# A change to a kernel

A Trainium2 kernel in raw Bass. Each change is traced through the code before it is run; then its result is given, and at the end why.

## The inputs

From the reference program:

~~~python
D_MODEL = 1024
BATCH = 1
SEQ = 512
DEPTH = 2
PLE_DIM = 256
D_FF = 2816
ROPE_THETA = 10000.0
EPS = 1e-6
NEG = -1e30
Q_BLOCK = 128
S5_WIDTH = 512
S5_GROUP = 16
S5_GROUPS = S5_WIDTH // S5_GROUP
S5_STATE = 64
NSA_HEADS = 8
NSA_KV_HEADS = 2
NSA_GQA = NSA_HEADS // NSA_KV_HEADS
NSA_HEAD_DIM = 64
CMP_LEN = 32
CMP_STRIDE = 16
SEL_BLOCK = 64
SEL_TOP = 16
WINDOW = 512
FORCE_BONUS = 1000.0
NSA_Q = NSA_HEADS * NSA_HEAD_DIM
NSA_KV = NSA_KV_HEADS * NSA_HEAD_DIM
EVEN_SIZES = (S5_WIDTH, NSA_Q, NSA_KV, NSA_KV, NSA_KV, NSA_KV, NSA_KV, NSA_KV, 3 * NSA_HEADS)
EVEN_IN = sum(EVEN_SIZES)
EVEN_MIX = S5_WIDTH + NSA_Q
MLA_HEADS = 16
MLA_LATENT = 256
MLA_ROPE = 32
MLA_V_DIM = 64
IDX_HEADS = 8
IDX_DIM = 64
DSA_TOP = 256
ODD_SIZES = (MLA_HEADS * MLA_LATENT, MLA_HEADS * MLA_ROPE, MLA_LATENT, MLA_ROPE, IDX_HEADS * IDX_DIM, IDX_DIM, IDX_HEADS)
ODD_IN = sum(ODD_SIZES)
ODD_MIX = MLA_HEADS * MLA_V_DIM
kernel_name = "hybrid_s5_nsa_dsa_macaron_trunk"
~~~

The reference program's inputs, by name, type and shape:

~~~text
x: float32 [1, 512, 1024]
p: float32 [2, 1, 512, 256]
norm_g: float32 [2, 8, 1024]
ffn1_w_in: float32 [2, 1024, 5632]
ffn1_w_out: float32 [2, 2816, 1024]
ffn2_w_in: float32 [2, 1024, 5632]
ffn2_w_out: float32 [2, 2816, 1024]
ple_w_gate: float32 [2, 1024, 1024]
ple_w_proj: float32 [2, 256, 1024]
ev_w_in: float32 [1, 1024, 1816]
ev_w_out: float32 [1, 1024, 1024]
s5_a_re: float32 [1, 32, 64]
s5_a_im: float32 [1, 32, 64]
s5_b_re: float32 [1, 32, 64, 16]
s5_b_im: float32 [1, 32, 64, 16]
s5_c_re: float32 [1, 32, 16, 64]
s5_c_im: float32 [1, 32, 16, 64]
s5_log_dt: float32 [1, 32]
s5_d: float32 [1, 512]
s5_w_glu: float32 [1, 512, 512]
nsa_pe_k: float32 [1, 32, 64]
nsa_pe_v: float32 [1, 32, 64]
nsa_wk1: float32 [1, 2048, 64]
nsa_wk2: float32 [1, 64, 64]
nsa_wv1: float32 [1, 2048, 64]
nsa_wv2: float32 [1, 64, 64]
od_w_in: float32 [1, 1024, 5480]
od_kv_norm: float32 [1, 256]
od_w_uv: float32 [1, 16, 256, 64]
od_w_out: float32 [1, 1024, 1024]
~~~

## The kernel

This version passes the check below. Parts that the changes do not touch are left out, as marked.

~~~python
from contextlib import ExitStack, contextmanager
import numpy as np
import concourse.bass as bass
from concourse import mybir
F32 = mybir.dt.float32
F32R = mybir.dt.float32r
BF16 = mybir.dt.bfloat16
ALU = mybir.AluOpType
ACT = mybir.ActivationFunctionType
AX = mybir.AxisListType
P = 128
T = 512
D = 1024
DC = D // P
FF = 2816
FC = FF // P
# ... lines 17 to 20 left out
BANKS = 4
TT = T // P
NEG = -1e30
HD = 64
STATES = 64
PAIRS = 16
# ... lines 27 to 36 left out
CMP = 31
CMP_STRIDE = 16
CMP_LEN = 32
# ... lines 40 to 44 left out
STOP = None
def plan_of(stop):
    steps = []
    for layer in range(2):
        g = 8 * layer
        steps += [("norm_in", g), ("ffn", 2 * layer), ("norm_out", g + 1, 0.5), ("mark", f"h{layer}a"),
                  ("norm_in", g + 2), ("even", 0) if layer == 0 else ("odd", 0), ("norm_out", g + 3, 1.0),
                  ("mark", f"h{layer}b"),
                  ("norm_in", g + 4), ("ffn", 2 * layer + 1), ("norm_out", g + 5, 0.5), ("mark", f"h{layer}c"),
                  ("norm_in", g + 6), ("ple", layer), ("norm_out", g + 7, 1.0), ("mark", f"h{layer}d")]
# ... lines 55 to 58 left out
    def __init__(self, engine, semaphore, start=0):
        self.engine, self.semaphore, self.n, self.local = engine, semaphore, start, 0
    def by(self, instruction, k=1):
        instruction.then_inc(self.semaphore, k)
        self.n, self.local = self.n + k, self.local + k
        return self
    def past(self, k=1):
        self.n, self.local = self.n + k, self.local + k
        return self
    def wait(self, back=0):
        self.engine.wait_ge(self.semaphore, self.n - back)
        return self
@contextmanager
def looped(engine, trips, per, unit=None, units=0, out=None, outs=0):
# ... lines 73 to 88 left out
class Feed:
# ... lines 90 to 93 left out
    def arrivals(self):
        n = 16 * (self.u // SLOTS + 1)
        return n if self.it is None else self.it * (16 * self.per // SLOTS) + n
# ... lines 97 to 104 left out
UNITS = {"ffn": 2 * FC + FO * DC, "even": 12 + 3 + 2 + DC, "odd": 12 + 2 + 2 * 16 + DC, "ple": DC + 2}
def trunk(nc, ap):
    plan = plan_of(STOP)
    n_units = sum(UNITS.get(step[0], 0) for step in plan) + (4 if STOP and STOP[-1] != "d" else 0)
    with ExitStack() as ctx:
        def sb(name, shape, dt=F32):
            return ctx.enter_context(nc.sbuf_tensor(name, shape, dt))
        def sem(name):
            return ctx.enter_context(nc.semaphore(name))
        h = sb("h", [P, DC, T])
        raw = sb("raw", [P, SLOTS, UNIT])
        w_hi = sb("w_hi", [P, SLOTS, UNIT], F32R)
        w_lo = sb("w_lo", [P, SLOTS, UNIT], F32R)
        sg = sb("sg", [P, 2, T])
        ssum = sb("ssum", [P, T])
        std = sb("std", [P, T])
        rstd = sb("rstd", [P, T])
        tmp = sb("tmp", [P, 2, T])
# ... lines 123 to 128 stand in the diff
        stat = sb("stat", [P, 3, 24])
        sq = sg
        hn_at = nc.sbuf_base
        sb("hn_region", [P, 2 * DC, T])
        arena_at = nc.sbuf_base
        ARENA = 2 * FC * T * 4
        sb("arena", [P, 2 * FC, T])
        def placed(name, offset, shape, dt=F32, base=None):
            size = 4 * int(np.prod(shape[1:])) if dt is not BF16 else 2 * int(np.prod(shape[1:]))
            assert base is not None or offset + size <= ARENA, name
            return nc.alloc_sbuf_tensor_at(name, shape, dt, offset=(arena_at if base is None else base) + offset)
        KB = 1024
        hn = (placed("hn_hi", 0, [P, DC, T], F32R, hn_at), placed("hn_lo", 16 * KB, [P, DC, T], F32R, hn_at))
        y = placed("y", 0, [P, DC, T], F32, hn_at)
        s5w = placed("s5w", 0, [P, 16, T], F32, hn_at)
        hid = (placed("hid_hi", 0, [P, FC, T], F32R), placed("hid_lo", 44 * KB, [P, FC, T], F32R))
        gate = placed("gate", 0, [P, DC, T])
        p_raw = placed("p_raw", 16 * KB, [P, 2, T])
# ... lines 147 to 149 left out
        c_all = placed("c_all", 28 * KB, [P, 4, 2, 4, P])
        z_cut = (placed("z_hi", 28 * KB, [P, 4, T], F32R), placed("z_lo", 36 * KB, [P, 4, T], F32R))
        mixed = (placed("ev_hi", 44 * KB, [P, DC, T], F32R), placed("ev_lo", 60 * KB, [P, DC, T], F32R))
        ev_rot = placed("ev_rot", 60 * KB, [P, 2, T])
        ev_turn = placed("ev_turn", 64 * KB, [P, P])
# ... lines 155 to 159 left out
        cmp_stage = small_tile("cmp_stage", [P, T])
        cmp_mask = small_tile("cmp_mask", [P, TT, P], BF16)
        row_valid = small_tile("row_valid", [P, TT])
        pe_t = small_tile("pe_t", [P, 2, CMP_LEN])
# ... lines 164 to 173 left out
        b_cur = sb("b_cur", [P, 2, P])
# ... lines 175 to 185 left out
        b_raw = b_t = s5w[:, 14:16, :]
# ... lines 187 to 198 left out
        od_rot = placed("od_rot", 56 * KB, [P, 4, T])
        od_turn = placed("od_turn", 64 * KB, [P, 2, P])
        q_idx_t = placed("q_idx", 72 * KB, [P, 4, T])
        od_work = placed("od_work", 80 * KB, [P, 4, T])
        kv_gain = sb("kv_gain", [P, 2])
        w_idx = sb("w_idx", [P, DC, IDX_HEADS])
        w_idx_cut = (sb("w_idx_hi", [P, DC, IDX_HEADS], F32R), sb("w_idx_lo", [P, DC, IDX_HEADS], F32R))
        idx_w = sb("idx_w", [P, TT - 1, IDX_HEADS])
        top8 = sb("top8", [P, 8])
        count = sb("count", [P, 2])
# ... lines 209 to 215 left out
        banks = ctx.enter_context(nc.psum_tensor("banks", [P, BANKS, T], F32))
        total = ctx.enter_context(nc.psum_tensor("total", [P, T], F32))
        xb = ctx.enter_context(nc.psum_tensor("xb", [P, 3, T], F32))
        scores = [xb[:, 0, :], xb[:, 1, :]]
# ... lines 220 to 225 stand in the diff
        w_lo_done = sem("w_lo_done")
        unit_done = sem("unit_done")
        bank_free = sem("bank_free")
        val_raw = sem("val_raw")
        val_hi = sem("val_hi")
        val_cut = sem("val_cut")
        hid_hi_done = sem("hid_hi_done")
        hid_done = sem("hid_done")
# ... lines 234 to 242 left out
        dve_step = sem("dve_step")
# ... lines 244 to 279 left out
        EVEN_ROPED = [4, 5, 6, 7, 8, 10, 11]
        def dsa_items():
            return [(qt + 1, j, qt, 0) for j in range(4) for qt in range(TT)]
        def nsa_items():
# ... lines 284 to 296 stand in the diff
        def _(sp):
            for buf, name in CONSTS:
                sp.dma_start(buf, ap[name]).then_inc(consts_in, 16)
# ... lines 300 to 311 left out
            ups = sum(DC for s in plan if s[0] == "norm_out")
# ... lines 313 to 317 left out
        def _(pe):
            raise_first(pe, "pe")
            free, totals = Steps(pe, bank_free), Steps(pe, total_step)
            done, feed = Steps(pe, unit_done), Steps(pe, w_lo_done)
            h_squares, added = Steps(pe, h_squared), Steps(pe, y_added)
            stds, vals, hids = Steps(pe, std_done), Steps(pe, val_cut), Steps(pe, hid_done)
# ... lines 324 to 326 left out
            def passes(dst, a, b, first, last):
                for n, (s, m) in enumerate(((0, 0), (0, 1), (1, 0))):
                    ins = nc.tensor.matmul(dst, a[s], b[m], start=(first and n == 0), stop=(last and n == 2))
                return ins
            def take_unit():
                feed.past().wait()
                slot = unit.slot()
                unit.next()
                return w_hi[:, slot, :], w_lo[:, slot, :]
            def next_bank():
# ... lines 337 to 355 stand in the diff
                if totals.n:
                    stds.past().wait()
# ... lines 358 to 361 left out
            def norm_out():
                added.past(DC).wait()
# ... lines 364 to 382 stand in the diff
                    for o in range(4):
                        bank = next_bank()
                        for k in range(2):
                            ins = passes(banks[:, bank, :], cut(w, slice(None), slice(k * T + o * P, k * T + (o + 1) * P)),
                                         cut(p_cut, slice(None), k, slice(None)), k == 0, k == 1)
                    done.by(ins)
# ... lines 389 to 399 left out
            def s5_inputs():
                pe.wait_ge(dve_asks, 4)
                for c in range(2):
                    for q in range(4):
                        last = nc.tensor.transpose(xb[:, c, q * P:(q + 1) * P], b_bar[:, c, q * P:(q + 1) * P], ident[:, :])
                small.by(last)
                taken.past().wait()
            def s5_drive(j):
# ... lines 408 to 411 left out
                for c in range(2):
                    last = nc.tensor.matmul(banks[:, c, :], b_cur[rows, c, :], u_cur[rows, :], start=True, stop=True,
                                            tile_position=(32 * j, 0))
                bus.by(last)
            def s5_output(j):
# ... lines 417 to 419 left out
                for c in range(2):
                    last = nc.tensor.matmul(banks[:, 3, :], c_cur[:, c, j, :], xs[c], start=(j == 0 and c == 0),
                                            stop=(j == 3 and c == 1))
                pairs.by(last)
                if j == 3:
                    s5ys.past()
            def compress():
                pe.wait_ge(stage_in, 16 * len(EVEN_FIRST))
                for b in range(2):
                    pe.wait_ge(blk_done, b + 1)
                    for l in range(CMP_LEN):
                        last = nc.tensor.matmul(xb[:, b, 0:CMP], w1[b][:, l, :], blk[b][:, l, :],
                                                start=(l == 0), stop=(l == CMP_LEN - 1))
                    small.by(last)
# ... lines 434 to 444 left out
            def attention_item(n, items, value, probs):
                if 0 <= n - 1 < len(items):
# ... lines 447 to 450 left out
                    for b in range(w):
                        last = nc.tensor.transpose(flipped[m % 2][:, b * P:(b + 1) * P], probs[:, m % 2, b * P:(b + 1) * P],
                                                   ident[:, :])
                    flips.by(last)
# ... lines 455 to 458 left out
            def nsa_and_s5():
                items = nsa_items()
                with looped(pe, 4, {scored: 24, exped: 24, probd: 24, flips: 24, fliptaken: 24, pvs: 24,
                                    qs: 1, vals: 1, curs: 1, bus: 4, states: 4, pairs: 4, s5ys: 1}) as j:
                    qs.past().wait()
                    def score(n):
# ... lines 465 to 470 left out
                        mask = cmp_mask[:, qt, :] if br == 0 else causal_b[:, :]
                        scored.by(nc.tensor.matmul(dst[:, (w - 1) * P:w * P], ident_b[:, :], mask, start=False, stop=True))
                    def value(m):
                        w, half, qt, br = items[m]
                        cols = slice(HD * half, HD * half + HD)
                        if half == 0 and qt == 0 and br == 0:
                            vals.wait()
                        for b in range(w):
                            v = v_cmp[:, cols] if br == 0 else v_tm[:, b, (br - 1) * P + cols.start:(br - 1) * P + cols.stop]
                            last = nc.tensor.matmul(banks[cols, 2, qt * P:(qt + 1) * P], v,
                                                    s5w[:, 12 + m % 2, b * P:(b + 1) * P], start=(br == 0),
                                                    stop=(br == 2 and b == w - 1), tile_position=(0, HD * half))
                        pvs.by(last)
                    scores_of(0, items, score)
                    for n in range(len(items) + 2):
# ... lines 486 to 488 left out
                            s5_drive(n // 6)
                        if n % 6 == 1 and n > 6:
# ... lines 491 to 501 stand in the diff
                        turn(roped_chunks.index(r), turner_of(r))
                    if c in roped_chunks:
                        seen.append(c)
                all_taken()
                r = seen.pop()
# ... lines 507 to 513 stand in the diff
                    w = take_unit()
                    for t in range(TT):
                        for k in range(kn):
                            ins = passes(banks[:, tiles[t], 0:TM],
                                         cut(hn, slice(None), 3 * part + k, slice(t * P, (t + 1) * P)),
                                         cut(w, slice(None), slice(k * TM, (k + 1) * TM)),
                                         part == 0 and k == 0, part == 2 and k == kn - 1)
                    done.by(ins)
# ... lines 522 to 526 left out
                vals.past(4).wait()
                pe.wait_ge(s5_y_taken, s5ys.n)
                for _ in range(2):
                    w = take_unit()
                    for o in range(2):
                        bank = next_bank()
                        for k in range(4):
                            ins = passes(banks[:, bank, :], cut(w, slice(None), slice((2 * k + o) * P, (2 * k + o + 1) * P)),
                                         cut(z_cut, slice(None), k, slice(None)), k == 0, k == 3)
                    done.by(ins)
# ... lines 537 to 543 stand in the diff
                    for k in range(DC):
                        last = passes(xb[:, 2, 8 * t:8 * t + 8], cut(hn, slice(None), k, slice((1 + t) * P, (2 + t) * P)),
                                      cut(w_idx_cut, slice(None), k, slice(None)), k == 0, k == DC - 1)
                small.by(last)
# ... lines 548 to 561 left out
                vals.past(2).wait()
                for _ in range(2):
                    w = take_unit()
                    for t in range(TT):
                        bank = next_bank()
                        for k in range(2):
                            ins = passes(banks[:, bank, :], cut(c_cut, slice(None), k, slice(t * P, (t + 1) * P)),
                                         cut(w, slice(None), slice(k * T, (k + 1) * T)), k == 0, k == 1)
                    done.by(ins)
# ... lines 571 to 574 left out
                vals.wait()
                dense(DC, od_mixed)
            def dsa():
                items = dsa_items()
                with looped(pe, 4, {scored: 16, exped: 16, probd: 16, flips: 16, fliptaken: 16, pvs: 16,
                                    qs: 1, vals: 2, feed: 8, done: 8, free: 8}, unit, 8, out, 8) as it:
                    ws = {}
                    def project_part(j, part):
                        o, upper = part // 2, part % 2
                        if not upper:
                            ws[o] = take_unit()
# ... lines 586 to 588 left out
                        for k in range(4 * upper, 4 * upper + 4):
                            last = passes(banks[:, o, :], cut(ws[o], slice(None), slice(k * P, (k + 1) * P)),
                                          cut(hn, slice(None), k, slice(None)), k == 0, k == DC - 1)
                        if upper:
                            done.by(last)
                    def score_of(n):
                        w, j, qt, _ = items[n]
# ... lines 596 to 613 left out
                    def value(m):
                        w, j, qt, _ = items[m]
                        cols = slice(HD * (j % 2), HD * (j % 2) + HD)
                        if qt == 0 and j % 2 == 0:
                            if j:
                                pe.wait_ge(val_cut, vals.n - 1)
                            else:
                                vals.wait()
                            vals.past()
                        for b in range(w):
                            last = nc.tensor.matmul(banks[cols, 2 + j // 2, qt * P:(qt + 1) * P],
                                                    v_cur[:, b, HD * j:HD * j + HD], od_probs[:, 2 + m % 2, b * P:(b + 1) * P],
                                                    start=(b == 0), stop=(b == w - 1), tile_position=(0, HD * (j % 2)))
                        pvs.by(last)
                    for part in range(4):
                        project_part(0, part)
# ... lines 630 to 642 left out
            stages = {"norm_in": norm_in, "norm_out": norm_out, "ffn": ffn, "even": even, "odd": odd, "ple": ple}
            for step in plan:
                stages[step[0]]()
        @block.scalar
        def _(act):
            raise_first(act, "act")
            free, done = Steps(act, bank_free), Steps(act, unit_done)
# ... lines 650 to 656 left out
            def cut_unit():
                if unit.it is None and unit.u >= n_units:
# ... lines 659 to 663 left out
            def used(n=1, wait=True):
                for _ in range(n):
                    done.past().wait()
# ... lines 667 to 672 stand in the diff
                        act.wait_ge(x_in, 16 * DC)
                    else:
                        hs.past().wait()
                    if c >= 2:
                        act.wait_ge(total_step, totals.n + c - 1)
# ... lines 678 to 683 stand in the diff
            def norm_out(factor):
                totals.past().wait()
                col = 0 if factor == 1.0 else 1
                stds.by(nc.scalar.activation(std[:, :], total[:, :], ACT.Sqrt, bias=eps[:, col:col + 1],
# ... lines 688 to 693 left out
            def ffn():
                bank = out[0]
                with looped(act, FC // 2, {done: 4, free: 4, parts: 2, his: 4, hid_his: 2}, unit, 4) as it:
                    for k in range(2):
                        done.past().wait()
                        free.wait(2)
                        parts.by(nc.scalar.activation(sg[:, k, :], banks[:, (bank + 2 * k) % BANKS, :], ACT.Silu))
# ... lines 701 to 704 left out
                out[0] += 2 * FC
                with looped(act, 2, {done: 12, free: 4, y_squares: 4, added: 4, his: 12}, unit, 12) as it:
                    for k in range(4):
                        used(3)
# ... lines 709 to 720 stand in the diff
                out[0] += DC
                for n in range(2):
                    used()
# ... lines 724 to 729 stand in the diff
            flips, fliptaken, own = Steps(act, flip_done, 1), Steps(act, flip_taken, 1), Steps(act, act_step)
            gated, s5ys, scored = Steps(act, gates_done), Steps(act, s5_y_taken, 1), Steps(act, scores_done, 1)
            def attention_item(n, items, scale, probs, probs_t):
# ... lines 733 to 738 left out
                if 0 <= n - 1 < len(items):
                    m = n - 1
                    w = items[m][0]
                    flips.past().wait()
                    act.wait_ge(pv_done, pvs.n)
                    fliptaken.by(nc.scalar.activation(probs_t[:, m % 2, 0:w * P], flipped[m % 2][:, 0:w * P], ACT.Copy))
# ... lines 745 to 753 stand in the diff
                    if c == 1:
                        free.wait()
                        for k in range(2):
# ... lines 757 to 759 left out
                stds.by(nc.scalar.activation(std[:, :], total[:, :], ACT.Sqrt, bias=eps[:, 0:1], scale=1.0 / LATENT))
# ... lines 761 to 775 left out
                with looped(act, 4, {maxed: 16, exped: 16, flips: 16, fliptaken: 16, pvs: 16, qs: 1, own: 1,
                                     done: 8, free: 8, his: 8, raws: 2, val_his: 2}, unit, 8) as it:
                    act.wait_ge(scores_done, it * 16 + start)
                    act.wait_ge(pv_done, pvs.n)
                    own.by(nc.scalar.activation(v_cur, v_h[:, :, bass.ds(it * 256, 256)], ACT.Copy))
# ... lines 781 to 790 left out
                    free.past(8)
                out[0] += 20 + 2 * HEADS
                for c in range(DC):
# ... lines 794 to 802 stand in the diff
                out[0] += 12
                used(3)
                act.dma_start(b_raw, ap["s5_b"]).then_inc(stage_in, 16)
                stage[0] += 16
                for t in range(TT):
                    gated.by(nc.scalar.activation(gates[:, t, :], banks[:, (out[0] + t) % BANKS, 2 * P:TM], ACT.Sigmoid))
                    free.past()
                out[0] += TT
                for b in range(2):
                    asks.past().wait()
                    small.by(nc.scalar.activation(cmp_h[:, 2, 0:CMP], cmp_h[:, 1, 0:CMP], ACT.Sigmoid, scale=GELU))
                act.wait_ge(small_taken, 6)
                act.dma_start(c_all[:, :, :, :, :], ap["s5_c"]).then_inc(stage_in, 16)
                stage[0] += 16
                small.by(nc.scalar.activation(s5_v[:, 0, :], s5_prm[:, 2, :], ACT.Exp))
                asks.past().wait()
                own.by(nc.scalar.activation(s5_v[:, 3, :], s5_v[:, 1, :], ACT.Exp))
                own.by(nc.scalar.activation(s5_v[:, 6, :], s5_v[:, 4, :], ACT.Sin))
                small.by(nc.scalar.activation(s5_v[:, 7, :], s5_v[:, 5, :], ACT.Sin))
                asks.past(2).wait()
                act.wait_ge(stage_in, stage[0])
                items = nsa_items()
                with looped(act, 4, {maxed: 24, exped: 24, flips: 24, fliptaken: 24, pvs: 24, qs: 1,
                                     curs: 1, own: 4, s5ys: 1, raws: 1, val_his: 1}) as j:
                    act.wait_ge(scores_done, j * 24 + 1)
                    qs.by(nc.scalar.activation(q_cur[:, :], ev[:, j + 4, :], ACT.Copy))
                    s5ys.wait()
                    s5ys.past()
                    own.by(nc.scalar.activation(u_cur[:, :], ev[:, j, :], ACT.Copy))
                    own.by(nc.scalar.activation(b_cur[:, 0, :], b_t[:, 0, bass.ds(j * P, P)], ACT.Copy))
                    own.by(nc.scalar.activation(b_cur[:, 1, :], b_t[:, 1, bass.ds(j * P, P)], ACT.Copy))
                    own.by(nc.scalar.activation(c_cur, c_all[:, j, :, :, :], ACT.Copy))
# ... lines 835 to 854 left out
                out[0] += 4
                for c in range(DC):
                    used()
# ... lines 858 to 872 stand in the diff
                    odd()
                elif step[0] == "ple":
                    ple(step[1])
        @block.vector
        def _(dve):
            raise_first(dve, "dve")
            done, free = Steps(dve, unit_done), Steps(dve, bank_free)
            raws, vals = Steps(dve, val_raw), Steps(dve, val_cut)
            hids, hid_his = Steps(dve, hid_done), Steps(dve, hid_hi_done)
            y_squares, added = Steps(dve, y_squared), Steps(dve, y_added)
            stds, scaled, hs = Steps(dve, std_done), Steps(dve, scaled_done), Steps(dve, h_done)
            parts, own = Steps(dve, act_part), Steps(dve, dve_step)
            out = [0]
            last = [None]
            def did(instruction, steps=own, k=1):
                steps.by(instruction, k)
                last[0] = steps
            def settle():
                last[0].wait()
            def looped_dve(trips, per, tail):
                settle()
                last[0] = tail
# ... lines 895 to 900 left out
            def norm_in(g):
                root()
                for c in range(DC):
                    if c >= 2:
                        dve.wait_ge(val_cut, vals.n + c - 1)
                    did(nc.vector.scalar_tensor_tensor(tmp[:, c % 2, :], h[:, c, :], gains[:, g, c:c + 1], rstd[:, :],
                                                       ALU.mult, ALU.mult), raws)
                vals.past(DC)
# ... lines 909 to 919 left out
            def plain(c, bank):
                did(nc.vector.tensor_copy(y[:, c, :], banks[:, bank, :]), free)
# ... lines 922 to 928 left out
            def ffn():
                bank = out[0]
                with looped_dve(FC // 2, {done: 4, free: 4, parts: 2, hids: 2, hid_his: 2}, hids) as it:
                    for k in range(2):
                        done.past(2).wait()
                        parts.past().wait()
                        settle()
                        did(nc.vector.tensor_tensor(tmp[:, k, :], sg[:, k, :],
                                                    banks[:, (bank + 2 * k + 1) % BANKS, :], ALU.mult), free, 2)
                        hid_his.past().wait()
                        settle()
                        did(nc.vector.tensor_tensor(hid[1][:, it * 2 + k, :], tmp[:, k, :],
                                                    hid[0][:, it * 2 + k, :].bitcast(F32), ALU.subtract), hids)
                out[0] += 2 * FC
                clear_sum()
                with looped_dve(2, {done: 12, free: 4, y_squares: 4, added: 4}, added) as it:
                    for k in range(4):
                        done.past(3).wait()
                        take_y(it * 4 + k)
                out[0] += 4
            def ple():
                for c in range(DC):
                    done.past().wait()
# ... lines 952 to 956 left out
                for c in range(DC):
                    if c % 4 == 0:
                        done.past().wait()
# ... lines 960 to 973 left out
            def ts(dst, a, s1, s2, op0, op1=None, steps=own):
                settle()
                if op1 is None:
# ... lines 977 to 979 left out
            def rope_start(k, bank):
                settle()
                did(nc.vector.tensor_copy(tmp[:, k % 2, :], banks[:, bank, :]), free)
# ... lines 983 to 991 left out
            def s5_scalars():
# ... lines 993 to 1041 left out
                tt(v(19), v(14), a_im, ALU.mult)
                tt(v(18), v(18), v(19), ALU.subtract)
                tt(v(18), v(18), v(16), ALU.mult)
                col = lambda k: s5_v[:, k, :].rearrange("p (t o) -> p t o", o=1).to_broadcast([P, PAIRS, 32])
                m = lambda a: a.rearrange("p (t n) -> p t n", n=32)
                br, bi = b_raw[:, 0, :], b_raw[:, 1, :]
                dve.wait_ge(stage_in, 16 * len(EVEN_FIRST) + 32)
                tt(m(zs[0]), m(br), col(17), ALU.mult)
                tt(m(zs[1]), m(bi), col(18), ALU.mult)
                tt(b_bar[:, 0, :], zs[0], zs[1], ALU.subtract)
                tt(m(zs[0]), m(bi), col(17), ALU.mult)
                tt(m(zs[1]), m(br), col(18), ALU.mult)
                tt(b_bar[:, 1, :], zs[0], zs[1], ALU.add, asks)
# ... lines 1055 to 1060 left out
            def s5_part(q, j, part):
# ... lines 1062 to 1073 left out
                if part == 0:
# ... lines 1075 to 1081 left out
                elif part == 1:
                    doublings(range(7, POW))
                elif part == 2:
# ... lines 1085 to 1092 left out
                elif part == 3:
# ... lines 1094 to 1097 left out
                elif part == 4:
# ... lines 1099 to 1108 left out
            def s5_end(q):
                pairs.wait()
                settle()
                did(nc.vector.tensor_copy(s5_d[:, 4:5], s5_d[:, bass.ds(q, 1)]))
                settle()
                did(nc.vector.scalar_tensor_tensor(ev[:, q, :], u_cur[:, :], s5_d[:, 4:5], banks[:, 3, :], ALU.mult,
                                                   ALU.add), s5ys)
            def compress():
                settle()
                did(nc.vector.tensor_copy(cmp_mask[:, :, :].rearrange("p t n -> p (t n)"), cmp_stage[:, :]))
                for b, src in enumerate((kc_t, vc_t)):
                    for a in range(2):
                        part = src[:, CMP_STRIDE * a:CMP_STRIDE * (a + CMP)].rearrange("p (c l) -> p l c", l=CMP_STRIDE)
                        pe_ = pe_t[:, b, CMP_STRIDE * a:CMP_STRIDE * (a + 1)].rearrange(
                            "p (l o) -> p l o", o=1).to_broadcast([P, CMP_STRIDE, CMP])
                        tt(blk[b][:, CMP_STRIDE * a:CMP_STRIDE * (a + 1), :], part, pe_, ALU.add, own if a == 0 else blks)
# ... lines 1125 to 1160 left out
            def nsa_and_s5():
                for qt in range(TT):
                    g3 = gates[:, qt, :].rearrange("p (h b) -> p h b", b=3)[:, :, 0]
                    ts(g3, g3, row_valid[:, qt:qt + 1], None, ALU.mult)
                items = nsa_items()
                with looped_dve(4, {scored: 24, maxed: 24, exped: 24, probd: 24, own: 48 + OWN_S5, pvs: 24, raws: 1,
                                    vals: 1, curs: 1, bus: 4, states: 4, pairs: 4, s5ys: 1}, raws) as j:
# ... lines 1168 to 1177 left out
                    vals.wait()
                    did(nc.vector.tensor_copy(tmp[:, 0, :], banks[:, 2, :]), raws)
                    vals.past()
            def index():
# ... lines 1182 to 1189 left out
                for t in range(TT - 1):
# ... lines 1191 to 1206 left out
                    for _ in range(ROUNDS - 1):
# ... lines 1208 to 1226 left out
            def odd():
                dests = c_kv + [k_rope, k_idx] + q_idx + [q_rope[:, c, :] for c in range(4)]
                project(ODD_ROPED, dests, lambda c: (od_rot[:, 2, :], od_rot[:, 3, :]) if c in NARROW else
                        (od_rot[:, 0, :], od_rot[:, 1, :]))
                index()
                for half in range(2):
                    done.past().wait()
# ... lines 1234 to 1239 left out
                with looped_dve(4, {scored: 16, maxed: 16, exped: 16, probd: 16, own: 32, pvs: 16, raws: 2, vals: 2,
                                    done: 8, free: 8}, raws) as it:
                    def query(j, o):
                        done.past().wait()
# ... lines 1244 to 1247 left out
                    for n in range(len(items) + 1):
# ... lines 1249 to 1251 left out
                        if n in (10, 16):
                            pvs.past(8).wait()
                            vals.wait()
# ... lines 1255 to 1257 left out
                            vals.past()
                out[0] += 2 * HEADS
                clear_sum()
                for c in range(DC):
                    done.past().wait()
                    take_y(c)
# ... lines 1264 to 1271 stand in the diff
                for c in range(12):
                    done.past().wait()
                    bank = (out[0] + c) % BANKS
                    if c in roped_chunks:
                        rope_start(roped_chunks.index(c), bank)
                    else:
                        settle()
                        did(nc.vector.tensor_copy(dests[c], banks[:, bank, :]), free)
                    if waiting:
                        end()
                    if c in roped_chunks:
# ... lines 1283 to 1285 left out
            def even():
                dests = [ev[:, c, :] for c in range(4)] + q_t + [kc_t, vc_t, ks_t, kw_t]
                project(EVEN_ROPED, dests, lambda c: (ev_rot[:, 0, :], ev_rot[:, 1, :]))
                done.past(3).wait()
# ... lines 1290 to 1304 left out
                vals.past(4)
                for c in range(4):
                    if c % 2 == 0:
                        done.past()
                    small.past().wait()
                    if c >= 2:
                        dve.wait_ge(val_cut, vals.n + c - 1)
# ... lines 1312 to 1315 left out
                vals.past(4)
                out[0] += 4
                clear_sum()
                for c in range(DC):
                    done.past().wait()
                    take_y(c)
            did(nc.vector.memset(eps[:, 0:1], EPS))
            did(nc.vector.memset(eps[:, 1:2], 4 * EPS))
# ... lines 1324 to 1328 left out
            for step in plan:
                if step[0] == "norm_in":
                    norm_in(step[1])
                elif step[0] == "norm_out":
                    norm_out(step[1])
                elif step[0] == "ffn":
                    ffn()
                elif step[0] == "even":
                    even()
                elif step[0] == "odd":
                    odd()
                elif step[0] == "odd":
# ... lines 1341 to 1344 left out
        def _(pool):
            scaled, hs = Steps(pool, scaled_done), Steps(pool, h_done)
            his, los = Steps(pool, w_hi_done), Steps(pool, w_lo_done)
            val_his, vals = Steps(pool, val_hi), Steps(pool, val_cut)
# ... lines 1349 to 1370 left out
            def ffn():
# ... lines 1372 to 1375 left out
            def ple():
# ... lines 1377 to 1380 left out
            def even():
# ... lines 1382 to 1391 left out
            def odd():
# ... lines 1393 to 1409 left out
def tables():
# ... lines 1411 to 1420 left out
    cos64, sin64, turn64 = rotary(HD)
    cos32, sin32, turn32 = rotary(32)
# ... lines 1423 to 1425 left out
    last = at * CMP_STRIDE + CMP_LEN - 1
# ... lines 1427 to 1433 left out
def lay(inputs):
# ... lines 1435 to 1464 left out
    s5_b = np.zeros((2, STATES, 2, PAIRS, 2, 16), np.float32)
    s5_c = np.zeros((4, 2, STATES, 2, 4, 8, 16), np.float32)
    for c, part in enumerate(("re", "im")):
# ... lines 1468 to 1477 left out
    even = [blocks(np.concatenate([ev[:, 0:512], q_cols, ev[:, 1024:1408], ev[:, 1536:1664]], axis=1), P),
            rows(np.concatenate([ev[:, 1408:1536], ev[:, 1664:1792], ev[:, 1792:1816]], axis=1), 3, TM),
            blocks(inputs["s5_w_glu"][0], 2 * P), blocks(np.concatenate([ev_out[0:512], nsa_rows]), P)]
    odd = [blocks(odd_in, P), blocks(inputs["od_w_uv"][0].transpose(1, 0, 2).reshape(2 * P, D), T),
           blocks(od[:, 0:4096], P), blocks(inputs["od_w_out"][0], P)]
    units = []
    for layer, mixer in enumerate((even, odd)):
# ... lines 1485 to 1512 left out
~~~

## The check

Each version is built for the chip and then run in the instruction-level simulator with its race detector on. The run must end, and the outputs must be finite and agree with the reference within bounds. A version can fail by a data race, a semaphore race, a deadlock, NaN or inf, wrong values, a read of memory that it has not written, or a refusal by the build. The simulator fills memory that was never written with NaN and refuses most reads of bytes that still belong to an earlier tile.

## Change 1, to the kernel above

~~~diff
--- before.py
+++ after.py
@@ -123,6 +123,7 @@
         gains = sb("gains", [P, 16, DC])
         ones = sb("ones", [P, P])
         eps = sb("eps", [P, 2])
+        warmed = sb("warmed", [P, 1])
         ident = sb("ident", [P, P])
         ident_b = sb("ident_b", [P, P], BF16)
         causal_b = sb("causal_b", [P, P], BF16)
@@ -220,6 +221,7 @@
         flipped = [xb[:, 2, :], total[:, :]]
         consts_in = sem("consts_in")
         x_in = sem("x_in")
+        rotary_in = sem("rotary_in")
         stage_in = sem("stage_in")
         raw_in = [sem(f"raw_in{s}") for s in range(SLOTS)]
         w_hi_done = sem("w_hi_done")
@@ -284,13 +286,12 @@
             return [((1, qt + 1, qt + 1)[br], half, qt, br) for half in range(2) for qt in range(TT) for br in range(3)]
         CONSTS = [(gains[:, :, :], "gains"), (ident[:, :], "ident"), (sg[:, 0, 0:P], "causal"),
                   (kv_gain[:, :], "kv_gain"), (w_idx[:, :, :], "w_idx")]
-        EVEN_FIRST = [(ev_rot[:, 0, :], "cos64"), (ev_rot[:, 1, :], "sin64"), (ev_turn[:, :], "turn64"),
-                      (cmp_stage[:, :], "cmp_mask"), (row_valid[:, :], "row_valid"), (pe_t[:, :, :], "pe_t"),
+        EVEN_ROTARY = [(ev_rot[:, 0, :], "cos64"), (ev_rot[:, 1, :], "sin64"), (ev_turn[:, :], "turn64")]
+        EVEN_FIRST = [(cmp_stage[:, :], "cmp_mask"), (row_valid[:, :], "row_valid"), (pe_t[:, :, :], "pe_t"),
                       (w2[:, :, :], "w2"), (s5_prm[:, :, :], "s5_prm"), (s5_d[:, 0:4], "s5_d"),
                       (w1[0][:, :, :], "w1_k"), (w1[1][:, :, :], "w1_v")]
-        ODD_FIRST = [(od_rot[:, 0, :], "cos64"), (od_rot[:, 1, :], "sin64"), (od_rot[:, 2, :], "cos32"),
-                     (od_rot[:, 3, :], "sin32"), (od_turn[:, 0, :], "turn64"), (od_turn[:, 1, :], "turn32")]
-        BETWEEN = ["s5_b", "s5_c", "p_t"]
+        ODD_ROTARY = [(od_rot[:, 0, :], "cos64"), (od_rot[:, 1, :], "sin64"), (od_rot[:, 2, :], "cos32"),
+                      (od_rot[:, 3, :], "sin32"), (od_turn[:, 0, :], "turn64"), (od_turn[:, 1, :], "turn32")]
         def cut(pair, *index):
             return pair[0][index], pair[1][index]
         @block.sync
@@ -337,19 +338,21 @@
                 free.past().wait()
                 out[0] += 1
                 return (out[0] - 1) % BANKS
-            def columns(w, x, k0=0, kn=DC, bank=None, first=True, last=True):
+            def columns(w, x, k0=0, kn=DC, bank=None, first=True, last=True, cut_before=None):
                 if bank is None:
                     bank = next_bank()
                 for k in range(kn):
+                    if cut_before is not None:
+                        pe.wait_ge(val_cut, cut_before + k + 1)
                     ins = passes(banks[:, bank, :], cut(w, slice(None), slice(k * P, (k + 1) * P)),
                                  cut(x, slice(None), k0 + k, slice(None)), first and k == 0, last and k == kn - 1)
                 return ins, bank
             def looped_units(trips, per, outs, steps):
                 assert outs % BANKS == 0
                 return looped(pe, trips, {feed: per, done: per, free: outs, **steps}, unit, per, out, outs)
-            def dense(n, x):
-                for _ in range(n):
-                    done.by(columns(take_unit(), x)[0])
+            def dense(n, x, cut_before=None):
+                for i in range(n):
+                    done.by(columns(take_unit(), x, cut_before=cut_before if i == 0 else None)[0])
             def all_taken():
                 pe.wait_ge(bank_free, free.n + BANKS)
             def norm_in():
@@ -364,19 +367,22 @@
                 stds.past().wait()
                 totals.by(nc.tensor.matmul(total[:, :], ones[:, :], ssum[:, :], start=True, stop=True))
             def ffn():
-                vals.past(DC).wait()
+                before = vals.n
+                vals.past(DC)
                 with looped_units(FC // 2, 4, 4, {}):
-                    dense(4, hn)
-                hids.past(FC).wait()
+                    dense(4, hn, before)
+                before = hids.n
+                hids.past(FC)
                 with looped_units(2, 12, 4, {}):
                     for _ in range(4):
                         bank = None
                         for part, kn in enumerate((8, 8, 6)):
+                            pe.wait_ge(hid_done, before + 8 * part + kn)
                             ins, bank = columns(take_unit(), hid, 8 * part, kn, bank, part == 0, part == 2)
                             done.by(ins)
             def ple():
-                vals.past(DC).wait()
-                dense(DC, hn)
+                vals.past(DC)
+                dense(DC, hn, vals.n - DC)
                 vals.past(2).wait()
                 for _ in range(2):
                     w = take_unit()
@@ -491,11 +497,12 @@
                             s5_output(n // 6 - 1)
                     vals.past()
             def project(roped_chunks, turner_of):
-                pe.wait_ge(stage_in, 16 * len(EVEN_FIRST) if roped_chunks is EVEN_ROPED else
-                           16 * len(EVEN_FIRST + BETWEEN + ODD_FIRST))
                 seen = []
                 for c in range(12):
-                    dense(1, hn)
+                    dense(1, hn, vals.n - DC if c == 0 else None)
+                    if c == roped_chunks[0]:
+                        pe.wait_ge(rotary_in, 16 * len(EVEN_ROTARY if roped_chunks is EVEN_ROPED else
+                                                       EVEN_ROTARY + ODD_ROTARY))
                     if seen:
                         pe.wait_ge(bank_free, free.n - 1 + BANKS)
                         r = seen.pop()
@@ -507,7 +514,7 @@
                 turn(roped_chunks.index(r), turner_of(r))
                 ropes.past(len(roped_chunks))
             def even():
-                vals.past(DC).wait()
+                vals.past(DC)
                 project(EVEN_ROPED, lambda c: ev_turn[:, :])
                 tiles = [next_bank() for _ in range(TT)]
                 for part, kn in enumerate((3, 3, 2)):
@@ -537,7 +544,7 @@
                 vals.past(4).wait()
                 dense(DC, mixed)
             def odd():
-                vals.past(DC).wait()
+                vals.past(DC)
                 project(ODD_ROPED, lambda c: od_turn[:, 1 if c in NARROW else 0, :])
                 vals.past().wait()
                 for t in range(TT - 1):
@@ -667,6 +674,9 @@
                     cut_unit()
             def cut_value(dst, src):
                 val_his.by(nc.scalar.activation(dst, src, ACT.Copy))
+            def warm(func):
+                own.wait()
+                own.by(nc.scalar.activation(warmed[:, :], eps[:, 0:1], func))
             def norm_in():
                 for c in range(DC):
                     if h_squares.n < DC:
@@ -678,6 +688,7 @@
                     h_squares.by(nc.scalar.activation(sq[:, c % 2, :], h[:, c, :], ACT.Square))
                 totals.past(DC).wait()
                 stds.by(nc.scalar.activation(std[:, :], total[:, :], ACT.Sqrt, bias=eps[:, 0:1], scale=1.0 / D))
+            def cut_hn():
                 for c in range(DC):
                     raws.past().wait()
                     cut_value(hn[0][:, c, :], tmp[:, c % 2, :])
@@ -709,12 +720,10 @@
                         square_y(it * 4 + k)
                 out[0] += 4
             def ple(layer):
-                act.dma_start(p_raw[:, :, :], ap["p_t"][layer, :, :, :]).then_inc(stage_in, 16)
                 for c in range(DC):
                     used()
                     free.past().wait()
                     parts.by(nc.scalar.activation(gate[:, c, :], gate[:, c, :], ACT.Sigmoid))
-                stage[0] += 16
                 act.wait_ge(stage_in, stage[0])
                 for c in range(2):
                     cut_value(p_cut[0][:, c, :], p_raw[:, c, :])
@@ -724,6 +733,16 @@
                     for o in range(4):
                         square_y(4 * n + o)
             stage = [0]
+            def bring(kind, layer):
+                if kind == "ple":
+                    act.dma_start(p_raw[:, :, :], ap["p_t"][layer, :, :, :]).then_inc(stage_in, 16)
+                    stage[0] += 16
+                for buf, name in {"even": EVEN_ROTARY, "odd": ODD_ROTARY}.get(kind, []):
+                    act.dma_start(buf, ap[name]).then_inc(rotary_in, 16)
+                if kind == "even":
+                    for buf, name in EVEN_FIRST:
+                        act.dma_start(buf, ap[name]).then_inc(stage_in, 16)
+                    stage[0] += 16 * len(EVEN_FIRST)
             small, asks = Steps(act, small_act), Steps(act, dve_asks)
             curs, pairs, qs, pvs = Steps(act, cur_done), Steps(act, pair_used, 1), Steps(act, q_done), Steps(act, pv_done, 1)
             maxed, exped, probd = Steps(act, max_done), Steps(act, exp_done, 1), Steps(act, probs_done)
@@ -745,9 +764,6 @@
                     if m >= 1:
                         pvs.past()
             def odd():
-                for buf, name in ODD_FIRST:
-                    act.dma_start(buf, ap[name]).then_inc(stage_in, 16)
-                stage[0] += 16 * len(ODD_FIRST)
                 for c in range(12):
                     used()
                     free.past()
@@ -794,9 +810,6 @@
                     used()
                     square_y(c)
             def even():
-                for buf, name in EVEN_FIRST:
-                    act.dma_start(buf, ap[name]).then_inc(stage_in, 16)
-                stage[0] += 16 * len(EVEN_FIRST)
                 for c in range(12):
                     used()
                     free.past()
@@ -858,15 +871,22 @@
                     square_y(c)
             act.wait_ge(bank_free, BANKS)
             act.wait_ge(masks_done, 1)
+            own.by(nc.scalar.activation(warmed[:, :], eps[:, 0:1], ACT.Sqrt))
             for _ in range(SLOTS):
                 cut_unit()
-            for step in plan:
+            for n, step in enumerate(plan):
                 if step[0] == "norm_in":
                     norm_in()
+                    if plan[n + 1][0] == "ffn":
+                        warm(ACT.Silu)
+                    cut_hn()
                 elif step[0] == "norm_out":
+                    warm(ACT.Sqrt)
                     norm_out(step[2])
                 elif step[0] == "ffn":
                     ffn()
+                    if n + 3 < len(plan):
+                        bring(*plan[n + 3][0:2])
                 elif step[0] == "even":
                     even()
                 elif step[0] == "odd":
@@ -1264,8 +1284,8 @@
             def project(roped_chunks, dests, rotary_of):
                 waiting = []
                 vals.wait()
-                dve.wait_ge(stage_in, 16 * len(EVEN_FIRST) if roped_chunks is EVEN_ROPED else
-                            16 * len(EVEN_FIRST + BETWEEN + ODD_FIRST))
+                dve.wait_ge(rotary_in, 16 * len(EVEN_ROTARY if roped_chunks is EVEN_ROPED else
+                                                EVEN_ROTARY + ODD_ROTARY))
                 def end():
                     c = waiting.pop()
                     rope_end(roped_chunks.index(c), dests[c], *rotary_of(c))
~~~

### Trace

1. The hunks in order.
   - `warmed` [P,1] and semaphore `rotary_in` are added.
   - `EVEN_FIRST` shrinks from 11 entries to 8. Three go to `EVEN_ROTARY`, `ODD_FIRST` becomes `ODD_ROTARY` (6), and `BETWEEN` goes.
   - PE `columns`/`dense` take `cut_before`, waiting on `val_cut` per chunk.
   - PE `ffn` and `ple` wait per chunk on `val_cut`, and `ffn` waits per part on `hid_done`.
   - PE `project` drops its `stage_in` wait and waits on `rotary_in` at the first roped chunk. `even` and `odd` drop the whole `val_cut` wait.
   - ACT gains `warm`, `cut_hn` and `bring`. DMA starts move from `even`/`odd`/`ple` to just after the preceding `ffn`.
   - DVE `project` waits on `rotary_in` instead of `stage_in`.

2. Does `plan[n + 3]` name the mixer? `plan_of` lists "mark" entries, but PE runs `stages[step[0]]()` over the plan and has no key for "mark", so the marks must be dropped in the omitted lines. Then ffn is n, norm_out n+1, norm_in n+2, and even/odd/ple n+3. For an ffn before ple, n+3 is ple. After a mixer's norm_out comes norm_in and then ffn, so `plan[n + 1][0] == "ffn"` is also right.

3. May `bring` write the arena after ffn? `hid` covers 0 to 88 KB, `p_raw` is at 16 KB, `ev_rot` at 60, `od_rot` at 56. On ACT the second ffn loop does `used(3)` four times in each of two trips, and each `used` runs `done.past().wait()`. That is all 24 output units, whose `done` comes from the last matmul. PE has therefore read all of `hid` before ACT issues the DMAs. `y` lies in the hn region, not the arena. The other staged buffers were formerly loaded while `hn` was live, so they cannot lie on `hn`; the placements of `w1` and the small tiles are left out.

4. Per-chunk waits in PE `ffn`. `before = vals.n`, and chunk k waits for `before + k + 1`, so k=0 needs one and k=7 needs all eight. Later units of the trip follow that on the same queue. In the second loop, part 0 waits `before + 8`, part 1 `before + 8 + 8`, part 2 `before + 16 + 6` = before + 22 = FC. DVE writes `hid[1]` in order it*2+k, and `hids` is incremented there. `hids` is not in the PE loop's dictionary, so the thresholds are constants and trips after the first find them met. These close.

5. Can the early PE start block the cut? DVE's `norm_in` waits on `val_cut`, and ACT's `cut_hn` waits on `raws`. Neither waits for the PE unit that is now under way, and `next_bank` waits on frees of the previous stage. No cycle appears in the printed lines.

6. `rotary_in` counts. Even needs 16*3 = 48, and only the three EVEN_ROTARY DMAs have been issued by then. Odd needs 16*9 = 144, the full total. PE waits at c=4 for even, and the first `turn` is reached at c=5 when `seen` is nonempty. DVE waits before its first rotation. Both thresholds are full totals, which is what the Trainium skill's DMA page asks for, since an intermediate value does not tell which bytes have landed.

7. `warm`. `own.wait()` orders the writes to `warmed` on ACT; the first write at start gives count 1. Its source `eps[:, 0:1]` is memset by DVE ahead of the omitted lines 1324-1328; ACT waits on `bank_free` and `masks_done` first. Which instruction raises `masks_done` is not printed, so that edge stays open, though DVE's memsets are the first in its list.

8. What did the removed `stage_in` wait protect? Formerly DVE `project` waited for 16*11 = 176, meaning all eleven staging DMAs, including `cmp_stage`, `row_valid`, `pe_t`, `s5_prm`, `s5_d`, `w1` and `w2`. Now it knows only that cos64, sin64 and turn64 landed. The eight remaining DMAs count on `stage_in` (128).

9. Who reads those eight? DVE `compress` opens with `settle()` and then `tensor_copy(cmp_mask..., cmp_stage[:, :])`. It next reads `pe_t` in `tt(blk[b]..., part, pe_, ALU.add, ...)`. No `stage_in` wait stands in the function before these. `settle` waits on DVE's own last step only. The next printed DVE wait on `stage_in` is in `s5_scalars`, `16 * len(EVEN_FIRST) + 32` = 160, and it stands just before the reads of `b_raw`.

10. Does another engine carry the order to DVE? PE `compress` does `pe.wait_ge(stage_in, 128)`, but then waits `blk_done`, which DVE raises after reading `pe_t`; the edge runs from DVE to PE there. DVE's preceding printed wait is `done.past(3).wait()` for the v tiles, whose PE matmuls need only `w` and `hn`. ACT issued the DMAs but does not wait for them before `even`. The `rotary_in` total says nothing of later DMAs. So on the printed lines nothing orders the `cmp_stage` and `pe_t` loads before DVE's reads. Lines 1290-1304 of DVE `even` are left out and could hold a wait; they cannot be judged.

11. Second effect: is PE's `stage_in` ≥ 128 now unambiguous? ACT's even does `used(3)` and then `act.dma_start(b_raw, ap["s5_b"]).then_inc(stage_in, 16)`. ACT has not waited for the eight before that. Formerly PE had seen all eleven in `project`, before the `done` that releases ACT, so `s5_b` came after. Now the 16 counts of `s5_b` can fill in for a lagging `w1_v`, and PE's wait can be met by different increments. This is a possible semaphore race as well. In practice the loads have a norm_out, a norm_in and 15 units of time, so the values would likely be right.

12. Remaining readers. `row_valid` is read by DVE in `nsa_and_s5`; if `s5_scalars` runs first, its wait of 160 covers it, since 160 is every increment issued by then. ACT reads `s5_prm` after `small_taken` reaches 6, which rests on PE's compress and so on its 128. For ple, `stage[0]` is 160 + 16 = 176, waited on in full, then 192 for layer 1. Odd reads only rotary buffers, covered by 144.

13. Weighing. The arena reuse and the per-chunk waits hold. The two reads in DVE `compress` lost the printed waits that ordered them after their DMAs, and that stands on every schedule unless an omitted line restores it. The `s5_b` mix on `stage_in` is the next fault. The forecast is a data race between the `cmp_stage`/`pe_t` DMAs and DVE's compress, with a semaphore race on `stage_in` as the nearest alternative.

Verdict before the run: it fails with a data race (chance of passing: 24 in 100).

### Result

The version failed with a data race.

~~~text
RaceCondition: Single-core race (core 0)
READ(cmp_stage_69) without proper synchronization with prior op WRITE(cmp_stage_69) that updates stage_in to 16, but this READ only waited on stage_in >= 0. The prior op is SDMA packets on HWDGE queue of Activation (qActDynamicHW) engines 0,1,2,3,4,5,6,7,8,9,10,11,12,13,14,15 (#3 on engine 0).
Prior Instruction I-5429 : ACT DMACopy out=[dt.float32@cmp_stage_69_set:[[512, 128], [1, 512]]] in=[dt.float32@in_cmp_mask_set:[[512, 128], [1, 512]]] queue=qActDynamicHW mode=Copy oob_is_err=True cce_op=AluOpType.bypass single_packet=False ant_dge_precooked=True  update:S[stage_in]+=16
Current Instruction I-7634 : DVE TensorCopy wait:S[bank_free]>=72 out=[dt.bfloat16@cmp_mask_70_set:[[512, 128], [1, 512]]] in=[dt.float32@cmp_stage_69_set:[[512, 128], [1, 512]]]  update:S[dve_step]++1
~~~

## Trying a fix

Steps 9 and 10 found this fault: the DVE TensorCopy of cmp_stage knows only stage_in >= 0, while the load raises it to 16. Step 11 found its neighbour, the s5_b count that can stand in for a lagging load in any wait for 128.

~~~diff
--- before.py
+++ after.py
@@ -816,4 +816,5 @@
                 out[0] += 12
                 used(3)
+                act.wait_ge(stage_in, stage[0])
                 act.dma_start(b_raw, ap["s5_b"]).then_inc(stage_in, 16)
                 stage[0] += 16
@@ -1135,4 +1136,5 @@
                                                    ALU.add), s5ys)
             def compress():
+                dve.wait_ge(stage_in, 16 * len(EVEN_FIRST))
                 settle()
                 did(nc.vector.tensor_copy(cmp_mask[:, :, :].rearrange("p t n -> p (t n)"), cmp_stage[:, :]))
~~~

DVE now waits for all 128 counts before cmp_stage and pe_t. ACT waits for the same 128 before it issues s5_b, so no later increment can stand in for a counted one on DVE or PE. All eight loads are issued before either wait, so no cycle arises. The remaining risk is a second race hidden so far, in the left-out lines or in the use of warmed, rotary_in or the per-chunk waits. Chance of passing: 77 in 100.

The patched version passed the check.

The run confirms that the order now given is enough for the check; the patched version was not run on a chip. The patch cures the fault and keeps every hunk of the change. It gives up some overlap: ACT issues `s5_b`, and does all its work behind it, only after the eight staging loads have landed, and DVE's `compress` waits for all eight although its printed lines read only `cmp_stage` and `pe_t`. Neither hunk was run alone, so the need for the wait on ACT rests on step 11.

## Why change 1 failed

Before the change, DVE's `project` waited for `16 * len(EVEN_FIRST)` with eleven entries, 176, and that wait stood ahead of everything in `compress`. PE's `project` held the same wait, which also kept `s5_b` behind all eleven loads.

The deciding rule is the Trainium skill's DMA page: only the full increment means that the data has landed. By it a chip could read a stale mask whenever the load is late; not run.

The same rule bears on a wait for 128. It is sound only if each increment that it does not count is ordered after the wait, or after the increments that it counts. The wait on ACT gives `s5_b` the second of these.

The trace in hindsight. Steps 8 to 10 decided it, and they hold: the wait of 176 removed, eight loads left on `stage_in`, and no printed wait before DVE's read of `cmp_stage`. Step 10's doubt about the left-out lines of DVE `even` is settled, since the read had waited on `stage_in >= 0` only. Steps 2, 3 and 7 leaned on left-out lines, as they say; step 5 also did, because the body of `root()` is not printed. The second fault, in step 11, was never reported by a run.

To carry over. When loads are split over two semaphores and a wait is moved to one of them, list every reader of the loads left on the other, engine by engine, and find the wait that each reader still has. Check also that no later load can fill that wait's count.
